# A change to a kernel

A Trainium2 kernel in raw Bass. Each change is traced through the code before it is run; then its result is given, and at the end why.

## The inputs

From the reference program:

~~~python
D_MODEL = 1024
BATCH = 1
SEQ = 512
DEPTH = 1
DEC_BATCH = 1
DEC_SEQ = 1024
PAST_LEN = 128
N_HEADS_ATTN = 8
QK_NOPE_DIM = 64
QK_ROPE_DIM = 32
V_HEAD_DIM = 64
Q_LORA_RANK = 256
KV_LORA_RANK = 128
ROPE_THETA = 10000.0
Q_BLOCK = 128
D_ATTN = N_HEADS_ATTN * V_HEAD_DIM
N_HEADS_SSD = 8
SSD_HEAD_DIM = 64
D_SSD = N_HEADS_SSD * SSD_HEAD_DIM
SSD_GROUPS = 2
D_STATE = 64
D_CONV = 5
CHUNK = 128
CONV_DIM = D_SSD + 2 * SSD_GROUPS * D_STATE
D_MIX = D_ATTN + D_SSD
D_IN_PROJ = Q_LORA_RANK + KV_LORA_RANK + QK_ROPE_DIM + D_SSD + CONV_DIM + 2 * N_HEADS_SSD
N_EXPERTS = 16
CAPACITY_FACTOR = 2
D_EXPERT = 2048
N_MOD = 6
EPS = 1e-6
kernel_name = 'hymba_mla_ssd_ec_moe_encoder'
_drawn_inputs = setup_inputs
def setup_inputs(seed: int = 0) -> dict:
    key = jax.random.key(seed)
    ks = jax.random.split(key, 32)
    f32 = jnp.float32
    nrm = lambda k, shape, sc: jax.random.normal(k, shape, f32) * sc
    gain = lambda k, shape: 1.0 + 0.05 * jax.random.normal(k, shape, f32)
    L = DEPTH
    dt0 = jnp.exp(jax.random.uniform(ks[14], (L, 2, N_HEADS_SSD), f32, math.log(1e-3), math.log(1e-1)))
    return {
        'x_prompt': nrm(ks[0], (BATCH, SEQ, D_MODEL), 1.0),
        'x_sample': nrm(ks[1], (DEC_BATCH, DEC_SEQ, D_MODEL), 1.0),
        'c_prompt': nrm(ks[2], (BATCH, D_MODEL), 1.0),
        'c_sample': nrm(ks[3], (DEC_BATCH, D_MODEL), 1.0),
        'w_ada': nrm(ks[4], (L, D_MODEL, N_MOD * D_MODEL), 0.5 * D_MODEL ** -0.5),
        'b_ada': nrm(ks[5], (L, N_MOD * D_MODEL), 0.01),
        'norm1_w': gain(ks[6], (L, D_MODEL)),
        'w_in': nrm(ks[7], (L, D_MODEL, D_IN_PROJ), D_MODEL ** -0.5),
        'q_norm_w': gain(ks[8], (L, Q_LORA_RANK)),
        'w_uq': nrm(ks[9], (L, Q_LORA_RANK, N_HEADS_ATTN * (QK_NOPE_DIM + QK_ROPE_DIM)), Q_LORA_RANK ** -0.5),
        'kv_norm_w': gain(ks[10], (L, KV_LORA_RANK)),
        'w_ukv': nrm(ks[11], (L, KV_LORA_RANK, N_HEADS_ATTN * (QK_NOPE_DIM + V_HEAD_DIM)), KV_LORA_RANK ** -0.5),
        'attn_norm_w': gain(ks[12], (L, D_ATTN)),
        'conv_w': nrm(ks[13], (L, D_CONV, CONV_DIM), D_CONV ** -0.5),
        'conv_b': nrm(ks[15], (L, CONV_DIM), 0.01),
        'a_log': jnp.log(jax.random.uniform(ks[16], (L, 2, N_HEADS_SSD), f32, 1.0, 16.0)),
        'dt_bias': dt0 + jnp.log(-jnp.expm1(-dt0)),
        'd_skip': gain(ks[17], (L, N_HEADS_SSD)),
        'ssd_norm_w': gain(ks[18], (L, D_SSD)),
        'w_out': nrm(ks[19], (L, D_MIX, D_MODEL), D_MIX ** -0.5),
        'norm2_w': gain(ks[20], (L, D_MODEL)),
        'w_router': nrm(ks[21], (L, D_MODEL, N_EXPERTS), D_MODEL ** -0.5),
        'w_gate': nrm(ks[22], (L, N_EXPERTS, D_MODEL, D_EXPERT), D_MODEL ** -0.5),
        'w_up': nrm(ks[23], (L, N_EXPERTS, D_MODEL, D_EXPERT), D_MODEL ** -0.5),
        'w_down': nrm(ks[24], (L, N_EXPERTS, D_EXPERT, D_MODEL), D_EXPERT ** -0.5),
        'final_norm_w': gain(ks[25], (D_MODEL,)),
    }
def setup_inputs(seed=0):
    import zlib
    import numpy as np
    out = dict(_drawn_inputs(seed))
    spreads = {}
    factors = {'b_ada': 3.719,
     'norm1_w': 3.203,
     'q_norm_w': 8.0,
     'kv_norm_w': 4.241,
     'attn_norm_w': 5.35,
     'conv_b': 8.0,
     'd_skip': 148.817,
     'ssd_norm_w': 4.385,
     'norm2_w': 5.853}
    for name, (base, spread) in spreads.items():
        noise = np.random.default_rng([zlib.crc32(name.encode()), seed]).standard_normal(out[name].shape)
        drawn = base * np.exp(spread * noise) if base else spread * noise
        out[name] = __import__('jax').numpy.asarray(drawn.astype(out[name].dtype))
    for name, factor in factors.items():
        out[name] = (out[name] * factor).astype(out[name].dtype)
    return out
~~~

## The kernel

This version passes the check below. Parts that the changes do not touch are left out, as marked.

~~~python
from contextlib import ExitStack
import concourse.bass as bass
from concourse import mybir
ALU = mybir.AluOpType
ACT = mybir.ActivationFunctionType
AX_X = mybir.AxisListType.X
F32 = mybir.dt.float32
U32 = mybir.dt.uint32
F32R = mybir.dt.float32r
P = 128
D = 1024
KD = D // P
T_OF = (512, 1024)
NT = sum(T_OF) // P
TILES = ((0, 4), (4, 12))
NH, DN, DR, DV = 8, 64, 32, 64
DQK = DN + DR
QL, KVL = 256, 128
NS, HP, DS = 8, 64, 64
DSSD = NS * HP
CONV = DSSD + 2 * 2 * DS
KC = CONV // P
TAPS = 5
NAT = QL + KVL + DR
Z0, X0, DT0 = NAT, NAT + DSSD, NAT + DSSD + CONV
DIN = DT0 + 2 * NS
NE, FE = 16, 2048
CAP = (64, 128)
# ... lines 29 to 41 left out
R_Z, R_XN, R_CB, R_CT, R_SF, R_SB = 0, 512, 1024, 1280, 1408, 1664
R_DT = 1920
RW = 1984
def tile_pipeline(eng, phases):
# ... lines 46 to 50 left out
    lo, hi = (TILES[1][0] - least + 1) // 2, (NT - most) // 2
# ... lines 52 to 65 left out
def request_pipeline(eng, r, phases, beside=None):
    first, n = TILES[r][0], TILES[r][1] - TILES[r][0]
# ... lines 68 to 74 left out
    lo = (1 - least) // 2
    hi = max(lo, (n - most) // 2) if beside is None else lo
# ... lines 77 to 89 left out
    def __init__(self, eng, sem, base=0):
        self.eng, self.sem, self.base, self.n = eng, sem, base, 0
# ... lines 92 to 95 left out
class Core:
    def __init__(self, nc, ctx, io):
        self.nc, self.ctx, self.io = nc, ctx, io
# ... lines 99 to 102 left out
        self.rows = self.sbuf("rows", [P, NROW])
# ... lines 104 to 113 left out
        self.nat = self.dram("latents", [NT, P, NAT])
# ... lines 115 to 118 left out
    def sbuf(self, name, shape, dtype=F32):
        return self.ctx.enter_context(self.nc.sbuf_tensor(name, shape, dtype))
    def small(self, name, shape, dtype=F32):
        return self.stage.enter_context(self.nc.sbuf_tensor(name, shape, dtype))
# ... lines 123 to 126 left out
    def sem(self, name):
        if name not in self.sems:
            self.sems[name] = self.nc.alloc_semaphore(name)
        return self.sems[name]
# ... lines 131 to 137 left out
    def dram(self, name, shape):
        return self.nc.dram_tensor(name, shape, F32, kind="Internal").ap()
class Arena:
    def __init__(self, *parts):
        self.parts = parts
    def at(self, start, *dims):
        n = 1
        for d in dims:
            n *= d
        for t, size in self.parts:
            if start < size:
                break
            start -= size
        assert start + n <= size, (start, n, size)
        v = t[:, start:start + n]
        names = ["a", "b", "c", "d"][:len(dims)]
# ... lines 154 to 160 stand in the diff
def mod_rows(nc, bank, silu, slab, k0, k1):
    for k in range(k0, k1):
        for q in range(4):
# ... lines 164 to 175 left out
    order.link(nc.vector.tensor_tensor(out[:], out[:], gain, ALU.mult))
def load_tile(sp, dst, x_of, g, request, sem):
    return sp.dma_start(dst, x_of[request][0][bass.ds((g - TILES[request][0]) * P, P), :]).then_inc(sem, 16)
# ... lines 179 to 197 stand in the diff
    z_s, nat_s = A.at(F_Z, DSSD), A.at(F_NAT, NAT)
    xnat = [A.at(F_X + 3 * DSSD if t in LATE_ODD else F_XNAT, DSSD) for t in range(NT)]
    xw = A.at(F_XW, 2, DSSD)
    bn = [A.at(F_BN + P * j, P) for j in range(2)]
    btz = [A.at(F_BTZ + 256 * j, 2, P) for j in range(2)]
    carry = [A.at(F_CARRY + 256 * j, 256) for j in range(2)]
    sb = A.at(F_SB, 7, 256)
    soft = [A.at(F_SOFT + 32 * i, 2, 16) for i in range(6)]
    dtr = [A.at(F_DTR + 32 * b, 2, 16) for b in range(2)]
    steps = [A.at(F_STEPS + 128 * b, 2, 4, 16) for b in range(2)]
# ... lines 208 to 220 stand in the diff
    heads = lambda t: t.rearrange("p (h e) -> p h e", h=NS)
    consts_in, silu_c, cleared, eps_done = sem("consts_in"), sem("silu_c"), sem("mod_cleared"), sem("eps_set")
    slab_in = [sem(f"ada_slab_in{s}") for s in range(SLABS)]
# ... lines 224 to 226 left out
    w_high, w_low = sem("w_in_high"), sem("w_in_low")
    x_order, rstd_done, xn_order, xn_ready = sem("x_act_order"), sem("x_rstd"), sem("x_rstd_order"), sem("xn_ready")
    turned, sh_act, sh_dve, high_done, low_done = (
        sem(n) for n in ("xn_turned", "h_full_act", "h_full_dve", "h_high", "h_low"))
    xbc_mm, xb_done, halo_done = sem("xbc_mm"), sem("xbc_done"), sem("xbc_halo")
    nat_mm, nat_free, z_mm, z_free = sem("nat_mm"), sem("nat_free"), sem("z_mm"), sem("z_free")
    tap0, taps = sem("conv_tap0"), sem("conv_order")
# ... lines 234 to 236 left out
        sem(n) for n in ("conv_silu", "b_groups", "x_turned", "cb_mm", "x_nat", "cb_out", "x_weighted", "state_mm", "state_scan"))
    a_done, carry_zero, back_done = sem("a_pos"), sem("carry_zero"), sem("back_scan")
    nat_out, z_out = sem("nat_out"), sem("ssd_z_out")
    xn_out, xn_out_late = sem("ssd_x_out"), sem("ssd_x_out_late")
    cb_out, ct_out, steps_out, sf_out = (
        [sem(f"ssd_{n}_out{j}") for j in range(2)] for n in ("cb", "ct", "steps", "sf"))
    sb_out = [sem(f"ssd_sb_out{r}") for r in range(2)]
    def request(t):
        return int(t >= TILES[1][0])
# ... lines 246 to 257 left out
    with nc.Block() as block:
        @block.sync
        def _(sp):
            for name, t in (("p_masks", core.masks), ("p_cols", core.cols), ("p_rows", core.rows), ("p_rope", core.rope)):
                sp.dma_start(t[:], io[name]).then_inc(consts_in, 16)
# ... lines 263 to 269 left out
            def load_nz(i, piece):
                sp.dma_start(raw_nz[i], w_in[:, 2 * i:2 * i + 2, 0:X0]).then_inc(piece_in[piece], 16)
# ... lines 272 to 277 left out
            sp.dma_start(raw_dt, w_in[:, :, DT0:DIN]).then_inc(piece_in[2], 16)
# ... lines 279 to 283 left out
            sp.wait_ge(w_low, 2)
            sp.dma_start(raw_x[0], w_in[:, 0:4, X0:DT0]).then_inc(piece_in[5], 16)
            sp.wait_ge(rows_mm, SLABS)
            sp.dma_start(raw_x[1], w_in[:, 4:8, X0:DT0]).then_inc(piece_in[6], 16)
# ... lines 288 to 291 left out
            def store_nat(t):
                sp.wait_ge(nat_free, t + 1)
                sp.dma_start(core.nat[t], nat_s).then_inc(nat_out, 16)
# ... lines 295 to 321 left out
            def store_back(r):
                lo, hi = TILES[r]
                sp.wait_ge(back_done, r + 1)
                sp.dma_start(core.ssd_in.rearrange("t p c -> p t c")[:, lo:hi - 1, R_SB:R_DT],
                             sb[:, 0:hi - lo - 1, :]).then_inc(sb_out[r], 16)
# ... lines 327 to 334 left out
            for p in range(1, NPAIR + 1):
# ... lines 336 to 340 left out
                for i in range(2):
                    store_steps(a1 + i)
                    if p < NPAIR:
                        store_nat(a + i)
                        store_z(a + i)
                    store_ct(a1 + i)
                for i in range(2):
# ... lines 348 to 353 stand in the diff
        def _(act):
            act.wait_ge(consts_in, 64)
            nc.scalar.activation(core.silu_c[:], core.cols[:, 0:2 * KD].rearrange("p (r k) -> p k r", r=2),
                                 ACT.Silu).then_inc(silu_c, 1)
            act.preload_act_table_set("natural_log_exp_and_others")
            nc.scalar.activation(a_pos, core.rows[:, ROW_ALOG:ROW_ALOG + 16], ACT.Exp).then_inc(a_done, 1)
            def stats(t):
                if has(t):
# ... lines 362 to 368 stand in the diff
                    act.wait_ge(x_order, 2 * t + 2)
                    if t > 1:
                        act.wait_ge(xn_ready, t - 1)
                    nc.scalar.activation(rstd[:, j:j + 1], lnv[:, j:j + 1], ACT.Exp, scale=-0.5).then_inc(rstd_done, 1)
            def shift(t):
                if has(t):
# ... lines 375 to 378 left out
                    for k in range(4):
                        ins = nc.scalar.activation(full[:, k, :], b_T[:, k * P:(k + 1) * P], ACT.Identity,
                                                   bias=core.mod[:, k, r:r + 1], scale=core.scale1[:, k, r:r + 1])
                    ins.then_inc(sh_act, 1)
            def high(t):
                if has(t):
# ... lines 385 to 390 left out
                    nc.scalar.activation(hT[p % 2][:, :, 0, t % 2 * P:t % 2 * P + P], full, ACT.Copy).then_inc(high_done, 1)
# ... lines 392 to 397 left out
            def take_nat(t):
                act.wait_ge(nat_mm, t + 1)
                if t:
                    act.wait_ge(nat_out, 16 * t)
# ... lines 402 to 443 left out
            def silu(t):
                if has(t):
# ... lines 446 to 450 left out
                    for c in range(KC):
# ... lines 452 to 465 left out
            act.wait_ge(eps_done, 1)
            stats(0)
# ... lines 468 to 473 stand in the diff
            weight(4)
            shift(1)
# ... lines 476 to 490 left out
            for p in range(1, NPAIR):
                a, q, last = 2 * p, p - 1, p == NPAIR - 1
# ... lines 493 to 523 left out
        def _(dve):
# ... lines 525 to 542 left out
            def low(t):
                if has(t):
                    dve.wait_ge(high_done, t + 1)
                    high = hT[t // 2 % 2][:, :, 0, t % 2 * P:t % 2 * P + P]
                    nc.vector.tensor_tensor(hT[t // 2 % 2][:, :, 1, t % 2 * P:t % 2 * P + P], full, high.bitcast(F32),
                                            ALU.subtract).then_inc(low_done, 1)
            def weight(i):
# ... lines 550 to 554 left out
                ins.then_inc(w_low, 1)
# ... lines 556 to 616 left out
            def convolve(q, taps_of):
                if 0 <= q < NPAIR:
                    if joined(q + 1):
                        dve.wait_ge(halo_done, q + 2)
                    for tap in taps_of:
                        for c in range(KC):
                            if tap == 1:
                                dve.wait_ge(tap0, KC * q + c + 1)
                            else:
                                dve.wait_ge(taps, 24 * q + KC * (tap - 2) + c + 1)
# ... lines 627 to 681 left out
            def back(r):
                lo, hi = TILES[r]
# ... lines 684 to 720 left out
            dve.wait_ge(w_low, 7)
# ... lines 722 to 787 left out
        def _(pe):
            def rows_to_columns(s):
                pe.wait_ge(rows_out, s + 1)
                nc.tensor.transpose(core.ps[5 + s % 2][:, 0:P], rows[s % 2], core.ident).then_inc(mod_turned, 1)
# ... lines 792 to 802 left out
            def terms(out, pairs, first=False):
                for k in range(KD):
                    if first:
                        pe.wait_ge(w_low, (3, 3, 4, 5)[k // 2])
# ... lines 807 to 809 left out
            def xbc(p, c):
                n = 3 * p + c // 2
                if c % 2 == 0:
# ... lines 813 to 817 left out
                    elif p == 0:
                        pe.wait_ge(w_low, 7)
# ... lines 820 to 829 left out
            def nat(t):
# ... lines 831 to 901 left out
            for t in range(2):
                nat(t)
                zed(t)
            channels(0)
            for p in range(1, NPAIR):
                a = 2 * p
                channels(p)
                nat(a)
                zed(a)
                nat(a + 1)
                chunk(a - 2)
                zed(a + 1)
                if p == NPAIR - 1:
# ... lines 915 to 917 left out
            chunk(NT - 2)
            chunk_state(NT - 3)
# ... lines 920 to 934 stand in the diff
    nc.vector.tensor_tensor(t[1], x2, sin, ALU.mult)
    nc.vector.tensor_tensor(t[2], x2, cos, ALU.mult)
    link(nc.vector.tensor_tensor(t[3], x1, sin, ALU.mult))
    nc.vector.tensor_tensor(out1, t[0], t[1], ALU.subtract)
# ... lines 939 to 947 stand in the diff
    cT = [A.at(A_CT2 + 384 * j, 3, P) for j in range(2)]
    rot = [A.at(A_KROT + 16 * i, 16) for i in range(4)]
    ss, ln, rstd = (core.small(f"kv_{n}{r}", [P, 2]) for n in ("ss", "ln", "rstd"))
    junk = A.at(A_KROT + 64, P)
    order_a, rstd_done, cn_done = sem("kv_act_order"), sem("kv_rstd"), sem("ckv_normed")
    turned, cT_done, kv_mm, rot_order = sem("ckv_turned"), sem("ckvT_done"), sem("kv_mm"), sem("k_rot_order")
    kn_done, v_done, k_turned, kT_act, kT_dve = (sem(n) for n in ("kn_done", "v_done", "k_turned", "kT_act", "kT_dve"))
# ... lines 955 to 967 stand in the diff
            nc.scalar.activation(junk, latent(g, 0, KVL), ACT.Square,
                                 accum_out=ss[:, j:j + 1]).then_inc(order_a, 1)
            act.wait_ge(order_a, g * 2 + 1)
            nc.scalar.activation(ln[:, j:j + 1], ss[:, j:j + 1], ACT.Ln, bias=core.eps[:, 0:1],
# ... lines 972 to 978 left out
        def take_kv(g, i, j):
            act.wait_ge(kv_mm, g + 1)
            kv = core.ps[1].rearrange("p (h e) -> p h e", h=4)
            nc.scalar.activation(kn[j][:, 0:4, 0:DN], kv[:, :, 0:DN], ACT.Copy)
            nc.scalar.activation(v[:, bass.ds(i * 512, 256)].rearrange("p (h e) -> p h e", h=4), kv[:, :, DN:],
                                 ACT.Copy).then_inc(v_done, 1)
        def take_kT(g, i, j):
            act.wait_ge(k_turned, g + 1)
            nc.scalar.activation(kT[0:DQK, 0:4, bass.ds(i * P, P)],
                                 core.ps[3][0:DQK, :].rearrange("p (h t) -> p h t", h=4), ACT.Copy).then_inc(kT_act, 1)
        request_pipeline(act, r, [(0, take_kT), (1, take_kv), (2, turned_c), (3, stats)], beside)
    def on_dve(dve, beside):
        dve.wait_ge(sem(f"kv_in{r}"), 16)
# ... lines 992 to 995 left out
        def take_kv(g, i, j):
# ... lines 997 to 1009 left out
            nc.vector.tensor_copy(v[:, bass.ds(i * 512 + 256, 256)].rearrange("p (h e) -> p h e", h=4),
                                  kv[:, :, DN:]).then_inc(kn_done, 1)
        def take_kT(g, i, j):
            dve.wait_ge(k_turned, g + 1)
            nc.vector.tensor_copy(kT[0:DQK, 4:8, bass.ds(i * P, P)],
                                  core.ps[4][0:DQK, :].rearrange("p (h t) -> p h t", h=4)).then_inc(kT_dve, 1)
        request_pipeline(dve, r, [(0, take_kT), (1, take_kv), (3, norm)], beside)
    def on_pe(pe, beside):
        pe.wait_ge(sem("w_ukv_in"), 16)
        def turn_c(g, i, j):
            pe.wait_ge(cn_done, g + 1)
            nc.tensor.transpose(core.ps[0][:, 0:P], cn[j][:, QL:], core.ident).then_inc(turned, 1)
        def expand(g, i, j):
            pe.wait_ge(cT_done, g + 1)
            for half in range(2):
                mm = nc.tensor.matmul(core.ps[1 + half], cT[j][:, 2, :], wukv[:, 512 * half:512 * half + 512],
                                      start=True, stop=True)
            mm.then_inc(kv_mm, 1)
        def turn_k(g, i, j):
            pe.wait_ge(kn_done, g + 1)
            pe.wait_ge(v_done, g + 1)
            for h in range(NH):
                mm = nc.tensor.transpose(core.ps[3 + h // 4][0:DQK, h % 4 * P:(h % 4 + 1) * P], kn[j][:, h, :],
# ... lines 1033 to 1037 left out
def mixers(core, A, r):
    nc, io, sem = core.nc, core.io, core.sem
    lo, hi = TILES[r]
    n_tiles = hi - lo
# ... lines 1042 to 1044 left out
    kT = A.at(A_KT, NH, 1024)
    wuq = A.at(A_WUQ, 2, NH * DQK)
    v = A.at(A_V, 8, NH, DV)
    prob = [A.at(A_P + 1024 * b, 1024) for b in range(2)]
    probT = [A.at(A_PT + 1024 * b, 8, P) for b in range(2)]
    qn = [A.at(A_QN + 768 * j, NH, DQK) for j in range(2)]
# ... lines 1051 to 1057 stand in the diff
    junk = A.at(A_JUNKM, 512)
    mix = [A.at(A_MIXT + 1024 * j, 8, P) for j in range(2)]
    tile = [A.at(A_REC + RW * j, RW) for j in range(2)]
    z, xnat, cb, ct = ([t[:, a:b] for t in tile] for a, b in ((R_Z, R_XN), (R_XN, R_CB), (R_CB, R_CT), (R_CT, R_SF)))
# ... lines 1062 to 1072 left out
    total = core.once("att_total", [P, 2, NH])
    inv = core.once("att_inv", [P, 2, NH])
    heads = lambda t: t.rearrange("p (h e) -> p h e", h=NS)
    cq_in, tile_in, mix_out = ([sem(f"{n}{j}") for j in range(2)] for n in ("cq_in", "ssd_tile_in", "mix_stored"))
    q_rstd_done, cq_normed, cq_turned, cqT_done, q_mm, q_copied, q_roped, q_turned, qT_done = (
        sem(n) for n in ("q_rstd", "cq_normed", "cq_turned", "cqT_done", "q_mm", "q_copied", "q_roped", "q_turned", "qT_done"))
    scored, topped, biased, exped, p_turned, pT_act, pT_dve = (
        sem(n) for n in ("scored", "topped", "biased", "exped", "p_turned", "pT_act", "pT_dve"))
    valued, oT_copied, o_back, o_done, o_rstd_done, o_normed, o_turned, o_mixed = (
        sem(n) for n in ("valued", "oT_copied", "o_back", "o_done", "o_rstd", "o_normed", "o_turned", "o_mixed"))
    act_order, o_order, rope_order, inv_done = sem("q_act_order"), sem("att_o_order"), sem("att_rope_order"), sem("att_inv")
    terms_f, terms_b, seg_mm, e_done, m_done, cbm_done, ctz_done, xdt_done, xd_done = (
        sem(n) for n in ("terms_f", "terms_b", "seg_mm", "seg_exp", "m_done", "cbm_done", "c_groups", "xdt_done", "xd_done"))
    off_mm, off_done, diag_mm, y_order, gated, y_sq, s_rstd_done, y_normed, y_turned, y_mixed = (
        sem(n) for n in ("off_mm", "off_done", "diag_mm", "y_order", "y_gated", "y_sumsq", "y_rstd", "y_normed", "y_turned", "y_mixed"))
# ... lines 1088 to 1091 left out
        sem(n) for n in ("late_slab_in", "late_rows_mm", "late_rows_out", "late_turned", "late_cols"))
    w_ada = io["w_ada"][0].rearrange("(k p) n -> p k n", p=P)
    load_keys, keys_act, keys_dve, keys_pe = keys(core, A, r)
    def tiles(eng, first, body, last):
        first()
# ... lines 1097 to 1102 left out
        for j in range(2):
            body(hi - 2 + j, n_tiles - 2 + j, j, True, j == 0, r == 0)
        last(hi - 1, 1)
    def after(i, more):
        return more or r == 0, i + 1 if more else 0
    def early(g):
        return isinstance(g, int) and g < 2
    def turn_of(g, j):
        return (g - j) * 8
    with nc.Block() as block:
        @block.sync
        def _(sp):
            if r == 0:
                load_keys(sp)
                sp.wait_ge(sem("ssd_z_out"), 16 * NT)
                sp.wait_ge(sem("ssd_x_out"), 16 * (NT - 2))
                sp.wait_ge(sem("ssd_x_out_late"), 32)
                for j in range(2):
                    for name in ("cb", "ct", "steps"):
                        sp.wait_ge(sem(f"ssd_{name}_out{j}"), 16 * NT // 2)
                    sp.wait_ge(sem(f"ssd_sf_out{j}"), 16 * NT // 2 + (0 if j else 32))
            sp.wait_ge(sem(f"ssd_sb_out{r}"), 16)
            def load_cq(g, j):
                if not (isinstance(g, int) and g < 2):
                    sp.wait_ge(cq_normed, g - 1)
                sp.dma_start(cq[j], core.nat[bass.ds(g, 1), :, 0:QL].rearrange("o p c -> p (o c)")).then_inc(cq_in[j], 16)
            def load_tile(g, j):
# ... lines 1130 to 1132 left out
            def load_w_out():
                sp.wait_ge(scored, NT * NH)
                for k in range(8):
                    sp.dma_start(A.at(A_WO, 8, D)[:, k, :], io["w_out"][0][k * P:(k + 1) * P, :]).then_inc(sem("w_out_in"), 16)
# ... lines 1137 to 1145 left out
            def first():
                if r:
                    sp.wait_ge(sem("kn_done"), NT)
# ... lines 1149 to 1157 stand in the diff
                    load_cq(g + 2, j)
                if before:
                    if after(i, more)[0]:
# ... lines 1161 to 1164 left out
            def last(g, j):
                if r:
                    load_w_out()
                    store(g, j)
                    for b in range(2):
                        sp.wait_ge(mix_out[b], hi // 2 * 16)
                    sp.wait_ge(sem("w_out_in"), 8 * 16)
            tiles(sp, first, body, last)
        @block.gpsimd
        def _(pool):
# ... lines 1175 to 1180 left out
            def first():
# ... lines 1182 to 1196 left out
        def _(act):
            act.preload_act_table_set("natural_log_exp_and_others")
            def front(step, g, i, j):
                if step == Q_STATS:
                    act.wait_ge(cq_in[j], turn_of(g, j) + 16)
                    nc.scalar.activation(junk[:, 0:QL], cq[j], ACT.Square,
                                         accum_out=q_ss[:, j:j + 1]).then_inc(act_order, 1)
                    act.wait_ge(act_order, g * 2 + 1)
                    nc.scalar.activation(q_ln[:, j:j + 1], q_ss[:, j:j + 1], ACT.Ln, bias=core.eps[:, 0:1],
                                         scale=1.0 / QL).then_inc(act_order, 1)
# ... lines 1207 to 1214 left out
                elif step in (Q_MM0, Q_MM1):
                    part, h0, h1 = (0, 0, 5) if step == Q_MM0 else (1, 5, 8)
                    act.wait_ge(q_mm, g * 2 + (part + 1))
                    nc.scalar.activation(qn[j][:, h0:h1, :].rearrange("p h e -> p (h e)"),
                                         b_x[:, 0:(h1 - h0) * DQK], ACT.Copy).then_inc(q_copied, 1)
            def exps(g, h, j):
                act.wait_ge(biased, g * NH + (h + 1))
                nc.scalar.activation(prob[h % 2][:, 0:keys_n], core.banks[:, h % 2 * 1024:h % 2 * 1024 + keys_n],
                                     ACT.Exp, bias=bias[:, h % 2:h % 2 + 1], scale=SCALE,
                                     accum_out=total[:, j, h:h + 1]).then_inc(exped, 1)
# ... lines 1225 to 1227 left out
            def o_stats(g, j):
                act.wait_ge(o_done, g + 1)
                nc.scalar.activation(junk, o[j][:, 0, :], ACT.Square, accum_out=o_ss[:, j:j + 1]).then_inc(o_order, 1)
                act.wait_ge(o_order, g * 2 + 1)
                nc.scalar.activation(o_ln[:, j:j + 1], o_ss[:, j:j + 1], ACT.Ln, bias=core.eps[:, 0:1],
                                     scale=1.0 / (NH * DV)).then_inc(o_order, 1)
# ... lines 1234 to 1244 left out
            def y_stats(g):
                act.wait_ge(gated, g + 1)
                for grp in range(2):
                    nc.scalar.activation(junk[:, 256 * grp:256 * grp + 256], y[:, 3, 256 * grp:256 * grp + 256],
                                         ACT.Square, accum_out=s_ss[:, grp:grp + 1]).then_inc(y_sq, 1)
# ... lines 1250 to 1258 left out
            def first():
# ... lines 1260 to 1265 left out
            def body(g, i, j, before, more, further):
                follows, place = after(i, more)
                for h in range(NH):
# ... lines 1269 to 1272 left out
                    act.wait_ge(p_turned, g * 2 * NH + (2 * h + 1))
# ... lines 1274 to 1301 left out
        def _(dve):
            def front(step, g, i, j):
                if step == Q_STATS:
                    dve.wait_ge(q_rstd_done, g + 1)
                    nc.vector.tensor_scalar(cn[j][:, 0:QL], cq[j], q_rstd[:, j:j + 1], None, ALU.mult).then_inc(cq_normed, 1)
# ... lines 1307 to 1313 left out
                elif step in (Q_T0, Q_T1):
                    part = step - Q_T0
                    dve.wait_ge(q_turned, g * 2 + (part + 1))
                    nc.vector.tensor_copy(qT[j][0:DQK, 4 * part:4 * part + 4, :],
                                          b_x[0:DQK, :].rearrange("p (h t) -> p h t", h=4)).then_inc(qT_done, 1)
            def tops(g, h):
                dve.wait_ge(scored, g * NH + (h + 1))
                nc.vector.tensor_reduce(top[:, h % 2:h % 2 + 1], core.banks[:, h % 2 * 1024:h % 2 * 1024 + keys_n],
                                        AX_X, ALU.max).then_inc(topped, 1)
                dve.wait_ge(topped, g * NH + (h + 1))
# ... lines 1324 to 1331 left out
            def masked(g, j):
                dve.wait_ge(tile_in[j], turn_of(g, j) + 16)
                nc.vector.tensor_copy(ctz[0:64, 0, :], ct[j][0:64, :])
                nc.vector.tensor_copy(ctz[64:128, 1, :], ct[j][64:128, :]).then_inc(ctz_done, 1)
# ... lines 1336 to 1387 left out
            def first():
# ... lines 1389 to 1448 left out
        def _(pe):
# ... lines 1450 to 1566 left out
            def first():
# ... lines 1568 to 1627 left out
A_OX = 10368
# ... lines 1629 to 1634 left out
def output(core, A):
    nc, io, sem = core.nc, core.io, core.sem
    wo, wr = A.at(A_WO, 8, D), A.at(A_WR, KD, NE)
    w_hi, w_lo = (core.small(f"w_out_{n}", [P, 8, D], F32R) for n in ("high", "low"))
# ... lines 1639 to 1642 left out
    junk = A.at(A_OX + 8 * D, D)
    gate_row = A.at(A_GROW, 2, D)
    aff = A.at(A_AFF, 512)
    ss, ln, rstd, top, total, inv = (core.small(f"out_{n}", [P, 2]) for n in ("ss", "ln", "rstd", "top", "total", "inv"))
# ... lines 1647 to 1650 left out
        sem(n) for n in ("gate_rows_mm", "gate_rows", "out_mm", "out_gated", "x2_done"))
    act_order, rstd_done, xn_done, turned, hT_act, hT_dve = (
        sem(n) for n in ("out_act_order", "out_rstd", "out_xn", "out_turned", "h2T_act", "h2T_dve"))
    logits, topped, exped, inv_done, soft_done, aff_turned, aff_done = (
        sem(n) for n in ("logits", "logit_top", "logit_exp", "logit_inv", "soft_done", "aff_turned", "aff_done"))
    w_high, w_low, mt_high, mt_low = (sem(n) for n in ("w_out_high", "w_out_low", "mixed_high", "mixed_low"))
# ... lines 1657 to 1659 left out
    with nc.Block() as block:
        @block.sync
        def _(sp):
            def front(g, j, r):
# ... lines 1664 to 1669 left out
                if isinstance(g, int) and g == 0:
                    sp.dma_start(wr, io["w_router"][0].rearrange("(k p) n -> p k n", p=P)).then_inc(sem("w_router_in"), 16)
# ... lines 1672 to 1681 left out
        def _(act):
            act.preload_act_table_set("natural_log_exp_and_others")
            def stats(g, j, r):
                act.wait_ge(x2_done, g + 3)
                nc.scalar.activation(junk, x2[j], ACT.Square, accum_out=ss[:, j:j + 1]).then_inc(act_order, 1)
                act.wait_ge(act_order, g * 2 + 1)
                nc.scalar.activation(ln[:, j:j + 1], ss[:, j:j + 1], ACT.Ln, bias=core.eps[:, 0:1],
                                     scale=1.0 / D).then_inc(act_order, 1)
# ... lines 1690 to 1697 left out
            def exp(g, j, r):
                act.wait_ge(topped, g * 2 + 2)
                nc.scalar.activation(soft[j][:, 0], core.ps[4][:, 0:NE], ACT.Exp, bias=top[:, j:j + 1],
                                     accum_out=total[:, j:j + 1]).then_inc(exped, 1)
# ... lines 1702 to 1715 left out
        def _(dve):
# ... lines 1717 to 1766 left out
            for k in range(8):
                dve.wait_ge(w_high, k + 1)
                nc.vector.scalar_tensor_tensor(out=w_lo[:, k, :], in0=wo[:, k, :], scalar=gain(k), in1=w_hi[:, k, :].bitcast(F32),
                                               op0=ALU.mult, op1=ALU.subtract).then_inc(w_low, 1)
# ... lines 1771 to 1783 left out
        def _(pe):
# ... lines 1785 to 1789 left out
            def project(half, g, j):
                cols = slice(512 * half, 512 * half + 512)
                for k in range(8):
                    if isinstance(g, int) and g + half == 0:
                        pe.wait_ge(w_low, k + 1)
# ... lines 1795 to 1825 left out
def choice(core, A):
    nc, sem = core.nc, core.sem
    left = [A.at(A_AFF, 512)[0:80, :], A.at(A_OX, 512)[0:80, :]]
    best, place, mirror, mirror_place, first, gap = (A.at(A_OX + 1024 + 128 * i, CAP[1])[0:80, :] for i in range(6))
# ... lines 1830 to 1832 left out
    with nc.Block() as block:
# ... lines 1834 to 1841 left out
        def _(dve):
# ... lines 1843 to 1853 left out
            nc.vector.tensor_tensor(first[low], best[low], mirror[low], ALU.is_ge)
            order.link(nc.vector.tensor_tensor(gap[low], place[low], mirror_place[low], ALU.subtract))
            order.link(nc.vector.tensor_tensor(gap[low], gap[low], first[low], ALU.mult))
# ... lines 1857 to 1867 left out
CT = sum(CAP)
SPLIT = ((1, 0, CAP[1]), (0, CAP[1], CT))
FS = FE // 512
UNITS = [(kind, fc) for fc in range(4) for kind in (0, 1)] + [(2, fc) for fc in range(4)]
NU = len(UNITS)
# ... lines 1873 to 1875 left out
def experts(core, A):
    nc, io, sem = core.nc, core.io, core.sem
    raw = [A.at(0, KD * 512), A.at(KD * 512, KD * 512), core.small("slab_down", [P, KD * 512])]
    w_hi, w_lo = (core.small(f"weights_{n}", [P, NU, 1024], F32R) for n in ("high", "low"))
# ... lines 1880 to 1892 stand in the diff
    pair_in = [[sem(f"pair_{kind}{half}_in") for half in range(2)] for kind in ("gate", "up", "down")]
    unit_hi, unit_lo, unit_used = sem("unit_high"), sem("unit_low"), sem("unit_used")
    xe_in, y_out = ([sem(f"{n}{b}") for b in range(2)] for n in ("xe_in", "y_scattered"))
    rows_copied, gain_mm, gain_done = sem("rows_copied"), sem("gain_rows_mm"), sem("gain_rows")
    x_turned, xT_act, xT_dve, x_split = sem("xe_turned"), sem("xeT_act"), sem("xeT_dve"), sem("xeT_split")
# ... lines 1898 to 1912 left out
    def spare(s, kind):
        return core.ps[2 * (s % 2) + kind][:, 2 * CT:2 * CT + P]
# ... lines 1915 to 1919 left out
    with nc.Block() as block:
# ... lines 1921 to 1983 left out
        def _(act):
# ... lines 1985 to 2002 left out
            def body(e, before, after):
                for n in range(FS * NU):
# ... lines 2005 to 2011 left out
                    if kind == 0:
# ... lines 2013 to 2016 left out
                        nc.scalar.activation(sil[:, fc % 2], sums[:, 0, fc % 2], ACT.Silu).then_inc(sil_done, 1)
# ... lines 2018 to 2036 left out
        def _(dve):
            def split(e, fs, n):
                dve.wait_ge(unit_hi, e * (FS * NU) + (fs * NU + n + 1))
                nc.vector.tensor_tensor(like(n, w_lo), unit_of(raw, n), like(n, w_hi[:].bitcast(F32)),
                                        ALU.subtract).then_inc(unit_lo, 1)
            def drain_x(e, s):
                dve.wait_ge(x_turned, e * TURNS + (s + 1))
                for k, r, at, c0, c1 in turned(s, 1)[1]:
                    ins = nc.vector.tensor_scalar(xT[:, k, c0:c1], spare(s, 1)[:, at:at + c1 - c0],
                                                  core.scale2[:, k, r:r + 1], core.mod[:, 3 * KD + k, r:r + 1],
                                                  ALU.mult, ALU.add)
                ins.then_inc(xT_dve, 1)
            def split_x(e):
                if not is_first(e):
# ... lines 2051 to 2059 stand in the diff
                gates = core.gates[0:n, bass.ds(e + 32 * r, 1)]
                if b == 0:
                    if not is_first(e):
# ... lines 2063 to 2072 left out
            def body(e, before, after):
                for n in range(FS * NU):
# ... lines 2075 to 2077 left out
                    if kind < 2:
                        dve.wait_ge(low_out, e * (2 * STEPS) + (2 * step + kind + 1))
                        nc.vector.tensor_tensor(sums[:, kind, fc % 2], core.ps[2 * (fc % 2) + kind][:, 0:CT],
                                                sums[:, kind, fc % 2], ALU.add).then_inc(sum_done, 1)
                    if kind == 1:
# ... lines 2083 to 2086 left out
                        full = h[:, fc % 2]
                        nc.vector.tensor_tensor(full, sil[:, fc % 2], sums[:, 1, fc % 2], ALU.mult).then_inc(hid_order, 1)
                        dve.wait_ge(hid_order, e * (2 * STEPS) + (2 * step + 1))
                        nc.vector.tensor_copy(h_parts[:, fc, 0:CT], full).then_inc(hid_order, 1)
# ... lines 2091 to 2123 left out
        def _(pe):
# ... lines 2125 to 2138 left out
            def unit(e, n, before, after):
# ... lines 2140 to 2158 left out
                else:
                    for b, tokens, w, first in ((0, sample_hi, w_hi, True), (0, sample_lo, w_hi, False),
                                                (0, sample_hi, w_lo, False), (1, prompt_pair, w_hi, True),
                                                (1, prompt_hi, w_lo, False)):
                        rows, last = tokens.stop - tokens.start, w is w_lo
# ... lines 2164 to 2169 left out
            def body(e, before, after):
                pe.wait_ge(x_split, e * 2 + 2)
# ... lines 2172 to 2186 left out
def final(core, A):
    nc, io, sem = core.nc, core.io, core.sem
    x = [A.at(D * j, D) for j in range(4)]
    y = [A.at(D * (4 + j), D) for j in range(4)]
    weight, junk = A.at(8 * D, D), A.at(9 * D, D)
    ss, rms, rstd = (core.small(f"final_{n}", [P, 4]) for n in ("ss", "rms", "rstd"))
    x_in, stored = ([sem(f"{n}{j}") for j in range(4)] for n in ("final_in", "final_out"))
    row_mm, row_done, act_order, root, y_done, x_free = (
        sem(n) for n in ("final_row_mm", "final_row", "final_act_order", "final_root", "final_y", "final_free"))
    def tiles(eng, body):
        for r, (lo, hi) in enumerate(TILES):
# ... lines 2198 to 2204 left out
    with nc.Block() as block:
# ... lines 2206 to 2212 left out
        def _(pool):
            def body(g, j, r):
                pool.wait_ge(y_done, g + 1)
                out = (io["y_prompt"], io["y_sample"])[r][0]
                pool.dma_start(out[bass.ds((g - TILES[r][0]) * P, P), :], y[j]).then_inc(stored[j], 16)
# ... lines 2218 to 2221 left out
        def _(act):
            def body(g, j, r):
                act.wait_ge(x_in[j], (g - j) * 4 + 16)
                nc.scalar.activation(junk, x[j], ACT.Square, accum_out=ss[:, j:j + 1]).then_inc(act_order, 1)
                act.wait_ge(act_order, g + 1)
                nc.scalar.activation(rms[:, j:j + 1], ss[:, j:j + 1], ACT.Sqrt, bias=core.eps[:, 0:1],
                                     scale=1.0 / D).then_inc(root, 1)
# ... lines 2229 to 2254 left out
def encoder_layer(nc, io):
    with ExitStack() as ctx:
        core = Core(nc, ctx, io)
        def run(stages, *sizes):
            with ExitStack() as memory:
                parts = [(memory.enter_context(nc.sbuf_tensor(f"arena_{stages[0].__name__}", [P, size], F32)), size)
                         if isinstance(size, int) else (size, SHARED) for size in sizes]
# ... lines 2262 to 2269 stand in the diff
            run([output, choice], shared, OUT - SHARED)
            run([experts], shared)
        run([final], ARENA)
        core.release()
_BIG = ["x_prompt", "x_sample", "w_ada", "w_in", "w_uq", "w_ukv", "w_out", "w_router", "w_gate", "w_up", "w_down"]
_OUTS = [("y_prompt", (1, 512, 1024)), ("y_sample", (1, 1024, 1024))]
def packed(inputs):
# ... lines 2277 to 2279 left out
    rows = np.concatenate([np.asarray(inputs[n[0]]).reshape(-1, P) for n in names])
    k, m = np.arange(P)[:, None], np.arange(P)[None, :]
    masks = np.stack([k == m, k <= m, k > m, k >= m, k < m, k < P + m], axis=1).astype(np.float32)
    vec = np.concatenate([np.asarray(inputs[n]).reshape(-1) for n in ("dt_bias", "a_log", "d_skip")])
# ... lines 2284 to 2286 left out
    return {
        "p_cols": np.ascontiguousarray(rows.T),
# ... lines 2289 to 2292 left out
def kernel(**inputs):
# ... lines 2294 to 2299 left out
    io = {n: nc.dram_tensor(n, a.shape, mybir.dt.from_np(a.dtype), kind="ExternalInput").ap() for n, a in arrays.items()}
    for name, shape in _OUTS:
        io[name] = nc.dram_tensor(name, shape, F32, kind="ExternalOutput").ap()
# ... lines 2303 to 2305 left out
~~~

## The check

Each version is built for the chip and then run in the instruction-level simulator with its race detector on. The run must end, and the outputs must be finite and agree with the reference within bounds. A version can fail by a data race, a semaphore race, a deadlock, NaN or inf, wrong values, a read of memory that it has not written, or a refusal by the build. The simulator fills memory that was never written with NaN and refuses most reads of bytes that still belong to an earlier tile. The race detector takes semaphore waits and drains, with what follows from them, as order. Queue order serves between TensorE's matmuls and transposes, except in the row-tile case below; on another engine it does not order a compute instruction's write after an earlier compute instruction's read, whatever the distance. It also counts as data races, when nothing orders them, two engines on one PSUM bank and 32-partition quadrant, reads included; two matmuls from different row tiles of one tiling mode into one bank and quadrant; and two Pool instructions in which different Q7 cores both read or both write the same 16 partitions, the cores being counted from each operand's start partition. A wait on an engine's compute instruction covers its earlier compute instructions. Most reads of SBUF or PSUM bytes last written under another tensor's name are refused, padding included.

## Change 1, to the kernel above

~~~diff
--- before.py
+++ after.py
@@ -154,7 +154,7 @@
         if len(dims) == 1:
             return v
         return v.rearrange(f"p ({' '.join(names)}) -> p {' '.join(names)}", **dict(zip(names, dims)))
-ARENA = 48768
+ARENA = 48256
 A_NAT = 25984
 A_SLAB, A_MODT = 25984, 30080
 SLABS = 4
@@ -179,19 +179,33 @@
 NPAIR = NT // 2
 LATE_ODD = (NT - 3, NT - 1)
 L_DT, L_Z, L_X = NAT, NAT + 16, NAT + 16 + DSSD
-F_X, F_FULL, F_XB, F_XC, F_XCT = 0, 2048, 3072, 6192, 7728
-F_XNAT, F_CB, F_Z, F_NAT, F_XW = 9264, 9776, 10288, 10800, 11216
-F_BN, F_BTZ, F_CARRY, F_SB = 12240, 12496, 13008, 13520
-F_SOFT, F_DTR, F_STEPS, F_DOUT, F_W, F_APOS = 15312, 15504, 15568, 15824, 15920, 15952
-F_SLAB, F_RAW_NZ, F_RAW_DT, F_RAW_X, F_MODT = 3072, (11264, 13120, 3072, 4928), 14976, (11264, 6784), 15104
-FRONT = 15968
+F_X, F_XB1, F_XC, F_XCT, F_XNAT, F_CB, F_XW, F_BN = 0, 2048, 3608, 5144, 6680, 7192, 7704, 8728
+F_SOFT, F_W, F_NAT, F_Z, F_DOUT = 8984, 9176, 9216, 9632, 10144
+F_BTZ, F_CARRY, F_SB, F_STEPS, F_DTR, F_APOS = 10240, 10752, 11264, 13056, 13312, 13376
+F_SLAB, F_RAW_NZ, F_RAW_X = 2048, (10240, 2048, 3904), (10240, 6144)
+FRONT = 13392
+E_FULL, E_XB0 = 0, 1024
+E_RAW_NZ, E_RAW_DT, E_MODT = 0, 1856, 1984
+E_NAT, E_WUKV, E_CQ = 0, 640, 1664
+E_SUMS, E_XT = 0, 768
+EARLY = 2584
+def early_keys(core, sp):
+    sem, E = core.sem, core.early
+    lo, hi = TILES[0]
+    sp.wait_ge(sem("nat_out"), 16 * NT)
+    sp.dma_start(E.at(E_NAT, hi - lo, NAT - QL), core.nat.rearrange("t p c -> p t c")[:, lo:hi, QL:NAT]
+                 ).then_inc(sem("kv_in0"), 16)
+    sp.dma_start(E.at(E_WUKV, NH * (DN + DV)), core.io["w_ukv"][0]).then_inc(sem("w_ukv_in"), 16)
+    for j in range(2):
+        sp.dma_start(E.at(E_CQ + QL * j, QL), core.nat[lo + j, :, 0:QL]).then_inc(sem(f"cq_in{j}"), 16)
 def inputs(core, A):
     nc, io, sem = core.nc, core.io, core.sem
     w_hi, w_lo = (core.small(f"w_in_{n}", [P, KD, DIN], F32R) for n in ("high", "low"))
     hT = [core.small(f"h_parts{b}", [P, KD, 2, 256], F32R) for b in range(2)]
     x = [A.at(F_X + D * j, D) for j in range(2)]
-    full, junk = A.at(F_FULL, KD, P), A.at(F_FULL, D)
-    xb = [A.at(F_XB + 1560 * b, KC, 260) for b in range(2)]
+    E = core.early
+    full, junk = E.at(E_FULL, KD, P), E.at(E_FULL, D)
+    xb = [E.at(E_XB0, KC, 260), A.at(F_XB1, KC, 260)]
     xc = [A.at(F_X if p == NPAIR - 1 else F_XC, KC, 256) for p in range(NPAIR)]
     xct = [A.at(F_XCT + KC * P * j, KC, P) for j in range(2)]
     cbuf = [A.at(F_CB + 256 * j, 256) for j in range(2)]
@@ -208,13 +222,13 @@
     dout, w = A.at(F_DOUT, 3, 2, 16), A.at(F_W, 2, 16)
     a_pos = A.at(F_APOS, 16)
     slab = [A.at(F_SLAB + 4096 * s, KD, 512) for s in range(2)]
-    raw_nz = [A.at(at, 2, X0) for at in F_RAW_NZ]
+    raw_nz = [E.at(E_RAW_NZ, 2, X0)] + [A.at(at, 2, X0) for at in F_RAW_NZ]
     raw_x = [A.at(at, 4, CONV) for at in F_RAW_X]
-    raw_dt = A.at(F_RAW_DT, KD, 16)
+    raw_dt = E.at(E_RAW_DT, KD, 16)
     pieces = [(slice(2 * i, 2 * i + 2), raw_nz[i], ((0, 0, Z0), (L_Z, Z0, X0))) for i in range(4)]
     pieces.insert(2, (slice(0, KD), raw_dt, ((L_DT, 0, 16),)))
     pieces += [(slice(4 * i, 4 * i + 4), raw_x[i], ((L_X, 0, CONV),)) for i in range(2)]
-    rows = [A.at(F_MODT + P * b, P) for b in range(2)]
+    rows = [E.at(E_MODT + P * b, P) for b in range(2)]
     ss, lnv, rstd = (core.small(f"in_{n}", [P, 2]) for n in ("ss", "ln", "rstd"))
     tot = core.tot
     b_T, b_N, b_Z, b_X, b_S1, b_S2, b_S3 = (core.ps[0], core.ps[1], core.ps[2], core.ps[3:5], core.ps[5], core.ps[6], core.ps[7])
@@ -348,6 +362,9 @@
                     store_x(a1 + i)
                 if p == 3:
                     store_back(0)
+            for name, n in (("h_high", NT), ("h_low", NT), ("xbc_halo", NPAIR), ("conv_order", 24 * (NPAIR - 1))):
+                sp.wait_ge(sem(name), n)
+            early_keys(core, sp)
             store_carry(NT - 1)
             store_back(1)
         @block.scalar
@@ -362,7 +379,7 @@
                     j = t % 2
                     act.wait_ge(x_in[j], 16 * (t // 2) + 16)
                     act.wait_ge(low_done, t // 2 * 2)
-                    nc.scalar.activation(junk, x[j], ACT.Square, accum_out=ss[:, j:j + 1]).then_inc(x_order, 1)
+                    nc.scalar.activation(w_lo[:, 0, 0:D] if t < 2 else junk, x[j], ACT.Square, accum_out=ss[:, j:j + 1]).then_inc(x_order, 1)
                     act.wait_ge(x_order, 2 * t + 1)
                     nc.scalar.activation(lnv[:, j:j + 1], ss[:, j:j + 1], ACT.Ln, bias=core.eps[:, 0:1],
                                          scale=1.0 / D).then_inc(x_order, 1)
@@ -468,6 +485,7 @@
             stats(1)
             for i in range(3):
                 weight(i)
+            act.wait_ge(w_low, 1)
             shift(0)
             weight(3)
             high(0)
@@ -920,15 +938,15 @@
             chunk(NT - 1)
             chunk_state(NT - 2)
             chunk_state(NT - 1)
-A_KT, A_WUQ, A_WUKV, A_V = 0, 8192, 9728, 10752
+A_KT, A_WUQ, A_V = 0, 8192, 10752
 A_P, A_PT = 14848, 16896
-A_KN, A_QN = 18944, 47232
+A_KN, A_QN = 18944, 46720
 A_CN, A_CT2 = 20480, 21248
 A_MIXT = 22016
-A_OT, A_ROT, A_CQ = 24064, 24576, 25088
+A_OT, A_ROT = 24064, 24576
 A_QT, A_O = 30976, 33024
 A_R, A_E, A_XDT, A_Y, A_CBM = 35072, 37120, 39168, 40192, 42240
-A_REC, A_JUNKM = 42752, 46720
+A_REC, A_JUNKM = 42752, 25088
 A_KROT = A_NAT + NT * (NAT - QL)
 def rope(nc, link, out1, out2, x1, x2, cos, sin, t):
     nc.vector.tensor_tensor(t[0], x1, cos, ALU.mult)
@@ -939,9 +957,9 @@
     return nc.vector.tensor_tensor(out2, t[2], t[3], ALU.add)
 def keys(core, A, r):
     nc, io, sem = core.nc, core.io, core.sem
-    nat = A.at(A_NAT, NT, NAT - QL)
+    nat = A.at(A_NAT, NT, NAT - QL) if r else core.early.at(E_NAT, TILES[0][1], NAT - QL)
     kT = A.at(A_KT, NH, 1024)
-    wuq, wukv = A.at(A_WUQ, 2, NH * DQK), A.at(A_WUKV, NH * (DN + DV))
+    wuq, wukv = A.at(A_WUQ, 2, NH * DQK), core.early.at(E_WUKV, NH * (DN + DV))
     kn = [A.at(A_KN + 768 * j, NH, DQK) for j in range(2)]
     v = A.at(A_V, 4096)
     cn = [A.at(A_CN + 384 * j, 384) for j in range(2)]
@@ -955,13 +973,10 @@
     def latent(g, lo, hi):
         return nat[:, bass.ds(g, 1), lo:hi].rearrange("p o c -> p (o c)")
     def load(sp):
-        sp.wait_ge(sem("nat_out"), 16 * NT)
-        latents = core.nat.rearrange("t p c -> p t c")
-        for s, (first, end) in enumerate(TILES):
-            if s:
-                sp.dma_start(wukv, io["w_ukv"][0]).then_inc(sem("w_ukv_in"), 16)
-            sp.dma_start(nat[:, first:end], latents[:, first:end, QL:NAT]).then_inc(sem(f"kv_in{s}"), 16)
+        first, end = TILES[1]
         sp.dma_start(wuq, io["w_uq"][0].rearrange("(k p) n -> p k n", p=P)).then_inc(sem("w_uq_in"), 16)
+        sp.dma_start(A.at(A_NAT, NT, NAT - QL)[:, first:end], core.nat.rearrange("t p c -> p t c")[:, first:end, QL:NAT]
+                     ).then_inc(sem("kv_in1"), 16)
     def on_act(act, beside):
         act.wait_ge(sem(f"kv_in{r}"), 16)
         def stats(g, i, j):
@@ -1051,7 +1066,7 @@
     qT = [A.at(A_QT + 1024 * j, NH, P) for j in range(2)]
     o = [A.at(A_O + 1024 * j, 2, NH * DV) for j in range(2)]
     oT = A.at(A_OT, NH * DV)
-    cq = [A.at(A_CQ + QL * j, QL) for j in range(2)]
+    cq = [core.early.at(E_CQ + QL * j, QL) for j in range(2)]
     cn = [A.at(A_CN + 384 * j, 384) for j in range(2)]
     cT = [A.at(A_CT2 + 384 * j, 3, P) for j in range(2)]
     rot = [A.at(A_ROT + P * i, NH, 16) for i in range(4)]
@@ -1149,9 +1164,7 @@
                     sp.wait_ge(sem("ckv_normed"), NT)
                     load_slab(0)
                 else:
-                    load_cq(lo, 0)
                     load_tile(lo, 0)
-                    load_cq(lo + 1, 1)
                     load_tile(lo + 1, 1)
             def body(g, i, j, before, more, further):
                 if further:
@@ -1880,13 +1893,13 @@
     xe = [core.small(f"rows{b}", [CAP[r], D]) for b, r in enumerate((1, 0))]
     y = [core.small(f"weighted{b}", [CAP[r], D]) for b, r in enumerate((1, 0))]
     gain = core.small("gain_rows", [P, 2, D])
-    xT = core.small("rowsT", [P, KD, CT])
+    xT = core.early.at(E_XT, KD, CT)
     x = core.small("rowsT_parts", [P, KD, 2 * CT], F32R)
     h = core.small("hidden", [P, 2, CT])
     h_parts = core.small("hidden_parts", [P, 4, 2 * CT], F32R)
     sample_hi, prompt_hi, prompt_pair, sample_lo = (slice(*s) for s in (
         (0, CAP[1]), (CAP[1], CT), (CAP[1], CT + CAP[0]), (CT + CAP[0], 2 * CT)))
-    sums = core.small("gate_up_sums", [P, 2, 2, CT])
+    sums = core.early.at(E_SUMS, 2, 2, CT)
     sil = core.small("silu_gate", [P, 2, CT])
     rows_in = [core.small(f"rows_in{b}", [CAP[r], 1], U32) for b, r in enumerate((1, 0))]
     rows_out = [core.small(f"rows_out{b}", [CAP[r], 1], U32) for b, r in enumerate((1, 0))]
@@ -2051,9 +2064,9 @@
                     dve.wait_ge(unit_used, e * (FS * NU) - (NU - UNITS.index((1, 3)) - 1))
                 dve.wait_ge(xT_act, e * TURNS + TURNS)
                 dve.wait_ge(xT_dve, e * TURNS + TURNS)
-                nc.vector.tensor_copy(x[:, :, 0:CT], xT[:]).then_inc(x_split, 1)
+                nc.vector.tensor_copy(x[:, :, 0:CT], xT).then_inc(x_split, 1)
                 dve.wait_ge(x_split, e * 2 + 1)
-                nc.vector.tensor_tensor(x[:, :, CT:2 * CT], xT[:], x[:, :, 0:CT].bitcast(F32), ALU.subtract).then_inc(x_split, 1)
+                nc.vector.tensor_tensor(x[:, :, CT:2 * CT], xT, x[:, :, 0:CT].bitcast(F32), ALU.subtract).then_inc(x_split, 1)
             def weigh(e, b):
                 r, _, _ = SPLIT[b]
                 n = CAP[r]
@@ -2262,8 +2275,9 @@
                 for stage in stages:
                     with ExitStack() as core.stage:
                         stage(core, Arena(*parts))
-        run([inputs], FRONT)
         with ExitStack() as both:
+            core.early = Arena((both.enter_context(nc.sbuf_tensor("h_or_keys_or_sums", [P, EARLY], F32)), EARLY))
+            run([inputs], FRONT)
             shared = both.enter_context(nc.sbuf_tensor("keys_or_w_out", [P, SHARED], F32))
             run([attend], shared, ARENA - SHARED)
             core.release()
~~~

### Trace

1. Hunks in order.
 - `ARENA` 48768 → 48256.
 - The `F_*` map is repacked, with `FRONT` 15968 → 13392. New `E_*` offsets, `EARLY = 2584` and `early_keys` appear.
 - In `inputs`, `full`, `junk`, `xb[0]`, `raw_nz[0]`, `raw_dt` and `rows` move to `core.early`.
 - `sp` gains four waits and `early_keys` before `store_carry(NT - 1)`.
 - `stats` writes `w_lo[:, 0, 0:D]` for t < 2.
 - `act` gains `act.wait_ge(w_low, 1)` before `shift(0)`.
 - In the `A_*` map, `A_WUKV` and `A_CQ` go, `A_QN` becomes 46720 and `A_JUNKM` 25088.
 - `keys`: `nat` for r = 0 and `wukv` move to early, and `load` is cut.
 - `mixers`: `cq` moves, and two `load_cq` calls go.
 - `experts`: `xT` and `sums` move to early, and `xT[:]` becomes `xT`.
 - `encoder_layer` allocates early before `run([inputs], FRONT)`.

2. Extents of the early tensor. `E_FULL` covers 0..1024. `xb[0]` holds KC·260 with KC = 768/128 = 6, so 1560, covering 1024..2584 = `EARLY`. `raw_nz[0]` is 2·X0, X0 = 416 + 512 = 928, so 0..1856. `raw_dt` is 8·16 = 128, 1856..1984. `rows` covers 1984..2240. Later, nat is 4·160 = 640, `wukv` 640..1664 and `cq` 1664..2176. In experts, CT = 192: `sums` is 768 and `xT` 8·192 = 1536, ending at 2304. All fit.

3. The front arena. `F_X` 0..2048; `F_XB1` 2048..3608; `F_XC` 1536 to 5144; `F_XCT` 2·768 to 6680; `F_XNAT` 512 to 7192; `F_CB` to 7704; `F_XW` 1024 to 8728; `F_BN` to 8984; `F_SOFT` 192 to 9176; `F_W` 32 to 9208; `F_NAT` 9216..9632; `F_Z` to 10144; `F_DOUT` 96 to 10240; `F_BTZ` 512; `F_CARRY` 512; `F_SB` 1792 to 13056; `F_STEPS` 256; `F_DTR` 64; `F_APOS` 16 to 13392. Steady buffers do not overlap. Slabs are 2048..10240. `raw_nz[1..3]` are 10240..12096, 2048..3904 and 3904..5760. `raw_x` holds 4·768 = 3072: 10240..13312 and 6144..9216.

4. Startup overlap: what else lives under `raw_x[0]`, 10240..13312? Before, `F_RAW_X[0]` was 11264..14336, over `F_XW`, `F_BN`, `F_BTZ`, `F_CARRY` and part of `F_SB`. Now it covers `F_BTZ`, `F_CARRY`, `F_SB` and `F_STEPS` 13056..13312. `F_STEPS` and `F_BTZ` are written later, and `F_DTR` and `F_APOS` (the latter written at the very start) lie at 13312 and above. `raw_x[0]` is consumed by low weight 5, `dve.wait_ge(w_low, 7)` stands before the main loop, and pe waits `w_low` 7 before the first xbc. Steps depend on `dt` from the nat matmul. `terms(..., first=True)` waits only `w_low` 5, so nat(0) can precede weight 6; the dt work sits on dve/act in lines left out. On dve, the printed `dve.wait_ge(w_low, 7)` precedes the lines that would form them.

5. `F_NAT` at 9216 and `F_Z` at 9632 lie clear of `raw_x[1]`, which ends at 9216, so `take_nat(0)` and its z twin cannot strike it. `F_SOFT` 8984..9176, `F_W` and `F_BN` 8728..8984 do lie inside it. Soft is written from dt after nat(0), possibly before `w_low` 7. Is raw_x[1] live then? pe's order is given: nat(0), zed(0), nat(1), zed(1), `channels(0)`; the act order in lines 476 to 490 is left out. Act runs `weight(i)` itself, and with 7 pieces `weight(5)` and `weight(6)` precede or follow there. The low half on dve also reads raw. An act write of soft before dve's weight 6 would be a race, but those lines are unseen and the forecast cannot rest on them.

6. The slabs, 2048..10240, against the raw pieces. `raw_nz[0]` (early 0..1856) and `raw_dt` are now off the slabs, so they can load at once. `raw_nz[1]` at 10240 is also off. `raw_nz[2]` and `raw_nz[3]`, 2048..5760, lie in slab 0 (2048..6144), where the former offsets 3072 and 4928 lay in the former slab 0 (3072..7168). `raw_x[1]` at 6144 lies in slab 1, as 6784 did, with `sp.wait_ge(rows_mm, SLABS)`. `raw_x[0]` overlays `raw_nz[1]`, as before (11264 on both), and `sp.wait_ge(w_low, 2)` closes that reuse. The categories of the map are unchanged.

7. `rows` was at 11264+… under the name `F_MODT` 15104, above everything; now it is 1984..2240 in early, inside `xb[0]` (1024..2584). `rows` is read by `rows_to_columns` on pe, which signals `mod_turned`. `xb[0]` is first written after `xbc(0, ...)`, behind `w_low` 7. Piece 6 loads after `rows_mm` = SLABS, not after the turns. pe issues them before its matmuls, and the xb copy waits on `xbc_mm`, a later pe instruction; a wait on an engine's compute instruction covers its earlier compute ones. `raw_nz[0]` 0..1856 and `raw_dt` end at 1984, so they also overlap `xb[0]` 1024..1984, and `w_low` 7 orders their readers before any xbc result.

8. `full` and `junk` over `raw_nz[0]`. `shift(0)` writes `full` 0..1024 of early. Readers of `raw_nz[0]` are act's weight(0) and dve's split for weight(0), signalling `w_low` 1. The added `act.wait_ge(w_low, 1)` sits before `shift(0)`, and `sh_dve` halves on dve follow dve's own `w_low`; dve also writes after its own read of `raw_nz[0]`. Is dve's shift after its own weight(0) in issue? Queue order does not order a write after an earlier read on dve, so a wait or an explicit drain would be needed. dve's shift(0) needs the PSUM turn of xn(0) and its own lines, among 525 to 542; unseen. Act's write and dve's write touch different k halves: act k 0..3 at 0..512, dve 512..1024.

9. `stats` for t < 2 writes `w_lo[:, 0, 0:D]` as junk. `w_lo` is F32R, [P, 8, DIN], DIN = 928 + 768 + 16 = 1712 ≥ 1024. An ACT write there is fp32 work output to F32R. Who writes `w_lo[:, 0]` next? dve's weight(0) for k 0..1, waiting on `w_high`, incremented by act's `weight(0)`, issued after stats(1), so act's junk writes are covered. Two Squares, t = 0 and 1: `act.wait_ge(x_order, 2t + 1)` sits between them. Later t ≥ 2 use `junk` = `full`, guarded by `low_done`: t = 2 waits 2, t = 3 waits 2. For t = 3, `full` may hold tile 2's shift if stats(3) follows shift(2); the same pattern was in place before with the same overlap of `full` and `junk`.

10. `early_keys` overwrites 0..2176 of early: `full` and `xb[0]`. It waits `h_high` and `h_low` ≥ 12 (act's and dve's reads of `full` done), `xbc_halo` ≥ 6 and `conv_order` ≥ 24·5 = 120. Pairs are 0..5. `xb[p % 2]`: the last user of `xb[0]` is pair 4. `convolve(q)` counts 24 per pair over taps 1..4, so q = 4 ends at 24·5 = 120; tap 0 is a predecessor of tap 1 by `tap0`. Halo n = 6 covers the copies from `xb[0]` to `xb[1]` if pair 5 increments; `joined(q + 1)` waits `halo_done` ≥ q + 2, so for q = 4 value 6 exists and counts unjoined pairs too. Pair 4 and 5 both lie in request 1, so 6 is reached.

11. Does that block deadlock? sp then has `store_carry(NT - 1)` and `store_back(1)` after, both only drains. Does any engine need these stores to reach the waited counts? sp's loop ends at p = NPAIR = 6, so stores through tile 11's nat precede; carry 11 is last. conv 120 and halo 6 do not depend on it. `nat_out` 16·12 comes from `store_nat` for p < 6, plus early tiles.

12. The semaphores inside `early_keys`. `kv_in0` 16 once: on_act waits 16. `kv_in1` 16. `w_ukv_in` is waited at 16. `cq_in0` and `cq_in1` get 16; `turn_of(0, 0) + 16` = 16 and `turn_of(1, 1) + 16` = 16 meet them. The body's `load_cq(g + 2, j)` supplies tiles 2, 3, then on, from request 0 into request 1; `first` for r = 1, lo = 4, never called `load_cq`. `core.nat[lo + j, :, 0:QL]` is read after the `nat_out` wait. `load` drops `nat_out`, but sp's earlier wait in program order and the block end cover DRAM order.

13. `nat` for r = 1 uses the arena, tiles 4..11 written; tiles 0..3 unwritten and unread, since request 1 runs g from 4. The `load` is called only under `r == 0`, so `A` is the same arena. Does a slab hit `A_NAT` 25984? `A_SLAB` equals it, 4096 long to 30080. `nat` spans 12·160 = 1920, to 27904; `load_slab(0)` for r = 1 waits `ckv_normed` NT. `A_KROT` 27904, rot 64 and junk 128 end at 28096.

14. `A_JUNKM` 25088..25600 takes the old `A_CQ` room; `A_QN` 46720 + 2·768 = 48256 = `ARENA`. `A_REC` 42752 + 2·1984 = 46720. Does `A_ROT` 24576 + 512 = 25088 touch junk? No. `A_WUKV`'s room 9728..10752 is unused now. `A_NAT` starts at 25984, after 25600.

15. `cq` reuse: `load_cq(g + 2)` waits `cq_normed` ≥ (g + 2) − 1. `wukv` must last into request 1's keys; experts' `sums` and `xT` are written after attend. Is `early` read under another name? It is one tensor, allocated in `both`, which also encloses experts. `xT` as an AP suits `tensor_copy(x[:, :, 0:CT], xT)`. `sums[:, 0, fc % 2]` slices a 4-D view. xT[:, k, c0:c1] is legal.

16. Space. During inputs: `w_hi` and `w_lo` 2·8·1712·4 = 109568 bytes; hT 2·8·512·4 = 32768; arena 13392·4 = 53568; early 10336. That is 206240, against the former 109568 + 32768 + 63872 = 206208. Growth is 32 bytes, with smalls and constants on top. In attend: 48256·4 + 10336 = 203360 against 195072, a growth of 8288 bytes. About 212,800 bytes are usable, which leaves about 9,400 for `core` constants (masks 6·128·4 = 3072, `rows`, `cols`, `rope`) and smalls. `final` uses `ARENA` alone. `core.rows` NROW and the rope width are not printed, so the total cannot be formed; the 512-word cut in `ARENA` suggests a budgeted fit. Experts trade `rowsT` 6144 and `sums` 3072 for 10336, a growth of 1120 bytes.

17. Weighing. No printed line yields a certain failure. The riskiest new access is `early_keys` over `full` and `xb[0]`, closed by the four waits before it. Next are the unseen soft and dve shift lines at startup, and the attend space. The forecast is a pass, with a race at startup as the likeliest alternative.

Verdict before the run: it passes the check (chance of passing: 70 in 100).

### Result

The version failed with a data race.

~~~text
RaceCondition: Single-core race (core 0)
WRITE(arena_attend) without proper synchronization with prior op READ(arena_inputs) that updates ssd_sf_out1 to 96, but this WRITE only waited on ssd_sf_out1 >= 80. The prior op is SDMA packets on HWDGE queue of SP (qSPDynamicHW) engines 0,1,2,3,4,5,6,7,8,9,10,11,12,13,14,15 (#117 on engine 0).
Prior Instruction I-274 :  SP DMACopy wait:S[state_scan]>=11 out=[dt.float32@ssd_tiles_set+2794880:[[1984, 128], [1, 256]]] in=[dt.float32@arena_inputs_set+11008:[[13392, 128], [1, 256]]] queue=qSPDynamicHW mode=Copy oob_is_err=True cce_op=AluOpType.bypass single_packet=False ant_dge_precooked=True  update:S[ssd_sf_out1]+=16
Current Instruction I-4448 : DVE TensorCopy out=[dt.float32@arena_attend_set+2816:[[40064, 128], [1, 256]]] in=[dt.float32@banks_set+1088:[[4096, 128], [128, 4], [1, 64]]]  update:S[kn_done]++1
~~~

## Trying a fix

The prior operation is the SP store of `carry[1]` (`F_CARRY` 10752 + 256 = 11008), the sixth increment of `ssd_sf_out1`, to 96. The current one is the DVE half of `take_kv` for i = 0: `A_V` 10752 + 256 - 8192 = 2816 in `arena_attend`. Behind early and the 8192 shared words, that is word 11008 of the front. Of the `early_keys` loads, DVE itself waited only for `kv_in0`. A later packet's write on one ring follows an earlier packet's read, so that wait used to cover all stores. `early_keys` now issues the load ahead of `store_carry(NT - 1)` and `store_back(1)`, leaving 80 covered. The repacked `F_SB` 11264..13056 also lies under `v`. Both writers of `v`, ACT and DVE, need `ssd_sf_out1` 96; a wait for `ssd_sb_out1` 16 goes beside it, for `sb`. Moving `early_keys` behind both stores would give up its early issue.

~~~diff
--- before.py
+++ after.py
@@ -996,4 +996,6 @@
             kv = core.ps[1].rearrange("p (h e) -> p h e", h=4)
             nc.scalar.activation(kn[j][:, 0:4, 0:DN], kv[:, :, 0:DN], ACT.Copy)
+            act.wait_ge(sem("ssd_sf_out1"), 16 * NT // 2)
+            act.wait_ge(sem("ssd_sb_out1"), 16)
             nc.scalar.activation(v[:, bass.ds(i * 512, 256)].rearrange("p (h e) -> p h e", h=4), kv[:, :, DN:],
                                  ACT.Copy).then_inc(v_done, 1)
@@ -1023,4 +1025,6 @@
             kv = core.ps[2].rearrange("p (h e) -> p h e", h=4)
             nc.vector.tensor_copy(kn[j][:, 4:8, 0:DN], kv[:, :, 0:DN])
+            dve.wait_ge(sem("ssd_sf_out1"), 16 * NT // 2)
+            dve.wait_ge(sem("ssd_sb_out1"), 16)
             nc.vector.tensor_copy(v[:, bass.ds(i * 512 + 256, 256)].rearrange("p (h e) -> p h e", h=4),
                                   kv[:, :, DN:]).then_inc(kn_done, 1)
~~~

Each `v` write now follows both late stores, whose final counts 96 and 16 are the ones that `mixers` already waits for; both are issued before the first block ends, so no deadlock arises. The last words of `sb`, 12800..13056, are met only by request 1, behind the same waits. No space is added. The `kT` writes stay behind earlier stores on the ring. What remains is a race hidden in attend or experts, whose left-out lines use the moved buffers. Chance of passing: 77 in 100.

The patched version passed the check.

The run confirms the waits as a set, not one by one, and not on a chip. They cure the fault and keep the load early; a late store now delays the `v` copies, not the earlier key steps. "Both writers of `v`, ACT and DVE, need `ssd_sf_out1` 96" is false of ACT: its halves, 10752..11008 and 11264..11520 first, miss `carry[1]`.

## Why change 1 failed

The deciding rule, from the Trainium skill's DMA page: within one engine's queue a later completion means that earlier descriptors have finished reading. Before the change `carry[1]` also lay at 13264..13520, beyond request 0's `v`, 10752..12800. A chip could be harmed by the failing version: by the same page the ordering a kernel has is a DMA's full semaphore count, and an early write would corrupt tile 11's stored carry (not run).

The trace in hindsight. Step 11 passed over the place: "`store_carry(NT - 1)` and `store_back(1)` after, both only drains". It asked only about deadlock, not what SBUF those stores still read. Step 12 then wrote that sp's earlier wait "and the block end cover DRAM order"; the wait on `nat_out` does, but the message shows that a block end does not complete an SP DMA in flight. Step 3 had `F_CARRY` 10752..11264 and the diff shows `A_V` at 10752, yet the two maps were never laid over each other.

The printed code sufficed to suspect a race of this kind: the diff shows the load issued ahead of those stores, the printed `store_back` reads `sb`, which lies under `v`, and the printed waits on `ssd_sf_out` and `ssd_sb_out` stand only on sp. The body of `store_carry` is left out; that it reads `carry[1]` comes from the message. Step 17 called `early_keys` "closed by the four waits before it"; those waits guard its own writes, not what its completions release while the later stores still read. The patched version leaves that issue order and puts the waits where `v` is written.

Step 6 is wrong that the overlay is "as before (11264 on both)": 11264 was formerly `raw_nz[0]`, with `raw_nz[1]` at 13120; `w_low` 2 covers either. Its "as 6784 did" is wrong too: the old `raw_x[1]`, 6784..9856, began in the old slab 0, 3072..7168. Nor are `raw_nz[0]` and `raw_dt` newly off the slabs: at 11264 and 14976 they already lay past the old slabs' end, 11264. Step 7's "11264+…" for the old `rows` should be 15104, and that was not "above everything": 15104..15360 ran over the end of `F_SB` (15312) and into `F_SOFT`.

To carry over. When a DMA load is moved ahead of earlier stores on its queue, list the later accesses that its semaphore used to hold behind those stores' reads. Lay the next stage's buffers over the store sources. Where they meet, find a wait that reaches the writing engine: for the full count of the store, or of a DMA issued after it on every ring that the store uses.
